# A change to a kernel

A Trainium2 kernel in Tile. Each change is traced through the code before it is run; then its result is given, and at the end why.

## The inputs

From the reference program:

~~~python
D_MODEL = 1024
BATCH = 1
SEQ = 512
DEPTH = 1
PLE_DIM = 256
RET_HEADS = 4
RET_QK_DIM = 256
RET_V_DIM = 512
RET_CHUNK = 128
MLA_HEADS = 8
MLA_NOPE_DIM = 128
MLA_ROPE_DIM = 64
MLA_QK_DIM = MLA_NOPE_DIM + MLA_ROPE_DIM
MLA_V_DIM = 128
MLA_Q_LORA = 384
MLA_KV_LORA = 256
ATTN_BLOCK = 128
D_FF = 4 * D_MODEL
ROPE_BASE = 10000.0
RMS_EPS = 1e-6
RET_QK_W = RET_HEADS * RET_QK_DIM
RET_V_W = RET_HEADS * RET_V_DIM
MLA_V_W = MLA_HEADS * MLA_V_DIM
IN_SIZES = (RET_QK_W, RET_QK_W, RET_V_W, RET_V_W, MLA_Q_LORA, MLA_KV_LORA, MLA_ROPE_DIM, D_MODEL, D_MODEL)
IN_WIDTH = sum(IN_SIZES)
kernel_name = "hybrid_retention_mla_gated_block"
_drawn_inputs = setup_inputs
def setup_inputs(seed: int = 0) -> dict:
    key = jax.random.key(seed)
    ks = jax.random.split(key, 24)
    def dense(k, shape, fan_in):
        return jax.random.normal(k, shape, jnp.float32) * (fan_in ** -0.5)
    def gain(k, n):
        return 1.0 + 0.05 * jax.random.normal(k, (DEPTH, n), jnp.float32)
    x = jax.random.normal(ks[0], (BATCH, SEQ, D_MODEL), jnp.float32)
    p = jax.random.normal(ks[1], (DEPTH, BATCH, SEQ, PLE_DIM), jnp.float32)
    offset = jax.random.randint(ks[2], (BATCH, 1), 0, 1024, dtype=jnp.int32)
    positions = offset + jnp.arange(SEQ, dtype=jnp.int32)[None, :]
    return {
        "x": x,
        "p": p,
        "positions": positions,
        "norm_mix": gain(ks[3], D_MODEL),
        "w_in": dense(ks[4], (DEPTH, D_MODEL, IN_WIDTH), D_MODEL),
        "ret_norm": gain(ks[5], RET_V_W),
        "q_lat_norm": gain(ks[6], MLA_Q_LORA),
        "kv_lat_norm": gain(ks[7], MLA_KV_LORA),
        "w_uq": dense(ks[8], (DEPTH, MLA_Q_LORA, MLA_HEADS * MLA_QK_DIM), MLA_Q_LORA),
        "w_ukv": dense(ks[9], (DEPTH, MLA_KV_LORA, MLA_HEADS * (MLA_NOPE_DIM + MLA_V_DIM)), MLA_KV_LORA),
        "q_norm": gain(ks[10], MLA_QK_DIM),
        "k_norm": gain(ks[11], MLA_QK_DIM),
        "w_br": dense(ks[12], (DEPTH, RET_V_W, D_MODEL), RET_V_W),
        "w_bm": dense(ks[13], (DEPTH, MLA_V_W, D_MODEL), MLA_V_W),
        "w_o": dense(ks[14], (DEPTH, D_MODEL, D_MODEL), D_MODEL),
        "norm_mlp": gain(ks[15], D_MODEL),
        "w_up": dense(ks[16], (DEPTH, D_MODEL, D_FF), D_MODEL),
        "w_down": dense(ks[17], (DEPTH, D_FF, D_MODEL), D_FF),
        "norm_ple": gain(ks[18], D_MODEL),
        "w_ple_gate": dense(ks[19], (DEPTH, D_MODEL, D_MODEL), D_MODEL),
        "w_ple": dense(ks[20], (DEPTH, PLE_DIM, D_MODEL), PLE_DIM),
    }
def setup_inputs(seed=0):
    import zlib
    import numpy as np
    out = dict(_drawn_inputs(seed))
    spreads = {}
    factors = {'ret_norm': 14.997,
     'q_lat_norm': 8.0,
     'kv_lat_norm': 8.0,
     'q_norm': 8.0,
     'k_norm': 8.0,
     'norm_ple': 61.116,
     'norm_mlp': 3.755}
    for name, (base, spread) in spreads.items():
        noise = np.random.default_rng([zlib.crc32(name.encode()), seed]).standard_normal(out[name].shape)
        drawn = base * np.exp(spread * noise) if base else spread * noise
        out[name] = __import__('jax').numpy.asarray(drawn.astype(out[name].dtype))
    for name, factor in factors.items():
        out[name] = (out[name] * factor).astype(out[name].dtype)
    return out
~~~

## The kernel

This version passes the check below.

~~~python
from contextlib import ExitStack
import numpy as np
import concourse.bass as bass
import concourse.tile as tile
from concourse import mybir
from concourse._compat import with_exitstack
F32 = mybir.dt.float32
F32R = mybir.dt.float32r
I32 = mybir.dt.int32
AF = mybir.ActivationFunctionType
ALU = mybir.AluOpType
AX = mybir.AxisListType
P = 128
S = 512
D = 1024
RH, RQK, RV = 4, 256, 512
MH, NOPE, ROPE, VD = 8, 128, 64, 128
QL, KVL = 384, 256
QKD = NOPE + ROPE
DFF = 4096
EPS = 1e-6
O_RQ, O_RK, O_RV, O_RG, O_CQ, O_CKV, O_KR, O_GR, O_GM = 0, 1024, 2048, 4096, 6144, 6528, 6784, 6848, 7872
G_MIX, G_RET, G_QL, G_KVL, G_QN, G_QA, G_QB, G_KN, G_KR, G_MLP, G_PLE, G_N = (
    0, 8, 24, 27, 29, 30, 31, 32, 33, 34, 42, 50)
C_ID, C_MASK, C_IND, C_INVR, C_INVM, C_SGN, C_N = 0, 128, 256, 260, 261, 262, 263
NDYN, NW, NRAW, AHEAD = 63, 3, 3, 1
def _tiles(w, rows, cols):
    m = w[rows][:, cols]
    nk = m.shape[0] // P
    return m.reshape(nk, P, m.shape[1]).transpose(1, 0, 2).reshape(P, nk * m.shape[1])
def _rng(a, n):
    return np.arange(a, a + n)
def chunk_specs():
    spec = {}
    def add(key, name, rows, cols):
        spec[key] = (len(rows) // P * len(cols), lambda w: _tiles(w[name], rows, cols))
    half = ROPE // 2
    cat = np.concatenate
    kr = cat([_rng(O_KR, half), _rng(O_KR + half, half), _rng(O_KR + half, half), _rng(O_KR, half)])
    first = cat([_rng(O_CKV, KVL), kr])
    full = _rng(0, D)
    for k in range(8):
        add(("a1", k), "w_in", _rng(k * P, P), first)
    for n in range(3):
        add(("cq", n), "w_in", full, _rng(O_CQ + n * P, P))
    for h in range(MH):
        spec["kq", h] = (2 * P + 3 * P, lambda w, h=h: cat([
            _tiles(w["w_ukv"], _rng(0, KVL), _rng(h * 256, P)), _tiles(w["w_uq"], _rng(0, QL), _rng(h * QKD, P))], axis=1))
    for p in range(4):
        add(("v", p), "w_ukv", _rng(0, KVL), cat([_rng(h * 256 + P, P) for h in (2 * p, 2 * p + 1)]))
    for gq in range(2):
        ac = cat([_rng((4 * gq + i) * QKD + NOPE, half) for i in range(4)])
        add(("qr", gq), "w_uq", _rng(0, QL), cat([ac, ac + half]))
    for n in range(8):
        add(("gr", n), "w_in", full, _rng(O_GR + n * P, P))
        for k in range(2):
            add(("gm", n, k), "w_in", _rng(k * S, S), _rng(O_GM + n * P, P))
        for key, name in (("bm", "w_bm"), ("o", "w_o"), ("pg", "w_ple_gate")):
            add((key, n), name, full, _rng(n * P, P))
    for h in range(RH):
        for key, o in (("rq", O_RQ), ("rk", O_RK)):
            for n in range(2):
                if h:
                    add((key, h, n), "w_in", full, _rng(o + h * RQK + n * P, P))
                else:
                    for k in range(2):
                        add((key, h, n, k), "w_in", _rng(k * S, S), _rng(o + h * RQK + n * P, P))
        for k in range(4):
            add(("rv", h, k), "w_in", _rng(2 * k * P, 2 * P), _rng(O_RV + h * RV, RV))
            add(("rg", h, k), "w_in", full, _rng(O_RG + h * RV + k * P, P))
            add(("br", h, k), "w_br", _rng(h * RV, RV), _rng(2 * k * P, 2 * P))
    for gg in range(2):
        for n in range(16):
            add(("up", gg, n), "w_up", full, _rng((16 * gg + n) * P, P))
        for n in range(8):
            for k in range(2):
                add(("dn", gg, n, k), "w_down", _rng((16 * gg + 8 * k) * P, D), _rng(n * P, P))
    for n in range(2):
        add(("ple", n), "w_ple", _rng(0, 256), _rng(4 * n * P, 4 * P))
    return spec
def constants():
    c = np.zeros((P, C_N), np.float32)
    c[:, C_ID:C_ID + P] = np.eye(P)
    c[:, C_MASK:C_MASK + P] = np.where(np.tril(np.ones((P, P))) > 0, 0.0, -1e30)
    for i in range(4):
        c[32 * i:32 * i + 32, C_IND + i] = 1.0
    c[:, C_INVR] = 10000.0 ** (-np.arange(128, dtype=np.float64) / 128)
    c[:, C_INVM] = np.tile(10000.0 ** (-np.arange(32, dtype=np.float64) / 32), 4)
    c[64:96, C_SGN] = -1.0
    c[96:128, C_SGN] = 1.0
    log_g = np.log1p(-np.exp2(-5.0 - np.arange(RH)))
    diff = (np.arange(640) - 128)[None, :] - np.arange(P)[:, None]
    dec = np.where(diff >= 0, np.exp(np.maximum(diff, 0)[None] * log_g[:, None, None]), 0.0) * RQK ** -0.5
    return c, dec.astype(np.float32)
@with_exitstack
def trunk_layer(ctx: ExitStack, tc: tile.TileContext, xT, pT, pos, gains, const, decay, wstream, outT):
    nc = tc.nc
    cpool = ctx.enter_context(tc.tile_pool(name="cpool", bufs=1))
    dyn = ctx.enter_context(tc.tile_pool(name="dyn", bufs=NDYN))
    wpool = ctx.enter_context(tc.tile_pool(name="wpool", bufs=NW))
    small = ctx.enter_context(tc.tile_pool(name="small", bufs=3))
    psum = ctx.enter_context(tc.tile_pool(name="psum", bufs=8, space=bass.MemoryType.PSUM))
    TT, STT, TS = nc.vector.tensor_tensor, nc.vector.scalar_tensor_tensor, nc.vector.tensor_scalar
    ACT = nc.scalar.activation
    def MM(*a, **k):
        return tc.keep_in_program_order(nc.tensor.matmul(*a, **k))
    def T(name, dtype=F32):
        return dyn.tile([P, S], dtype, tag="t", name=name)
    def B(name):
        return psum.tile([P, S], F32, tag="ps", name=name)
    def sm(name, m=4, keep=False):
        return small.tile([P, m], F32, tag=name if keep else f"s_{name}", name=name, bufs=1 if keep else 2)
    cst = cpool.tile([P, C_N], F32, tag="cst", name="cst")
    gn = cpool.tile([P, G_N], F32, tag="gn", name="gn")
    ones = cpool.tile([P, 32], F32, tag="ones", name="ones")
    maskr = cpool.tile([P, 3 * P], F32R, tag="maskr", name="maskr")
    identr = cpool.tile([P, P], F32R, tag="identr", name="identr")
    ath = cpool.tile([P, 1408], F32R, tag="ath", name="ath")
    atl = cpool.tile([P, 1408], F32R, tag="atl", name="atl")
    ident = cst[:, C_ID:C_ID + P]
    def g(col):
        return gn[:, col:col + 1]
    def at(j):
        o, n = ((640, 512), (256, 384), (1152, 256), (0, 256))[j]
        return ath[:, o:o + n], atl[:, o:o + n]
    spec = chunk_specs()
    offset, o = {}, 0
    for key, (width, _) in spec.items():
        offset[key] = o
        o += P * width
    steps, wt = [], {}
    def step(key, fn, *args):
        steps.append((key, fn, args))
    def load_chunk(key):
        width, o = spec[key][0], offset[key]
        nm = "_".join(str(x) for x in key)
        raw = wpool.tile([P, width], F32, tag="wraw", name="wr_" + nm, padded_shape=[P, 1024], bufs=NRAW)
        nc.sync.dma_start(raw, wstream[o:o + P * width].rearrange("(p c) -> p c", p=P))
        hi = wpool.tile([P, width], F32R, tag="whi", name="wh_" + nm, padded_shape=[P, 1024])
        lo = wpool.tile([P, width], F32R, tag="wlo", name="wl_" + nm, padded_shape=[P, 1024])
        ACT(hi, raw, AF.Copy)
        TT(lo, raw, hi.bitcast(F32), op=ALU.subtract)
        wt[key] = (hi, lo)
    def run_steps():
        order = list(dict.fromkeys(k for k, _, _ in steps if k is not None))
        assert set(order) == set(spec), set(order) ^ set(spec)
        rank = {k: i for i, k in enumerate(order)}
        loaded = len(wt)
        for key, fn, args in steps:
            if key is not None:
                while loaded < min(len(order), rank[key] + 1 + AHEAD):
                    load_chunk(order[loaded])
                    loaded += 1
                fn(wt[key], *args)
            else:
                fn(*args)
    def mm3(ps, stat, mov, first, last):
        (sh, sl), (mh, ml) = stat, mov
        MM(ps, sl, mh, start=first, stop=False)
        MM(ps, sh, ml, start=False, stop=False)
        MM(ps, sh, mh, start=False, stop=last)
    def cut(pair, a, n=P):
        return pair[0][:, a:a + n], pair[1][:, a:a + n]
    def split(src, name, scale=None, hi=None, lo=None):
        hi = T(name + "h", F32R) if hi is None else hi
        lo = T(name + "l", F32R) if lo is None else lo
        if scale is None:
            ACT(hi, src, AF.Copy)
            TT(lo, src, hi.bitcast(F32), op=ALU.subtract)
        else:
            ACT(hi, src, AF.Copy, scale=scale)
            STT(lo, src, scale, hi.bitcast(F32), op0=ALU.mult, op1=ALU.subtract)
        return hi, lo
    def proj(ps, acts, w, base=0, stride=P, k0=0, k1=None):
        n = len(acts)
        for k in range(k0, n if k1 is None else k1):
            mm3(ps, cut(w, base + (k - k0) * stride), acts[k], k == 0, k == n - 1)
        return ps
    def rsqrt(y, a, m):
        t = sm(f"nt{m}", m)
        TS(y.bitcast(I32), a.bitcast(I32), 1, None, op0=ALU.logical_shift_right)
        TS(y.bitcast(I32), y.bitcast(I32), -1, 0x5F3759DF, op0=ALU.mult, op1=ALU.add)
        for _ in range(3):
            TT(t, y, y, op=ALU.mult)
            STT(t, t, -0.5, a, op0=ALU.mult, op1=ALU.mult)
            STT(y, t, 1.5, y, op0=ALU.add, op1=ALU.mult)
    def stats(st, sq, rows=P, mov=None, first=True, last=True):
        mov = ones[0:rows, 0:1] if mov is None else mov
        for b in range(4):
            MM(st[:, b], sq[0:rows, b * P:b * P + P], mov, start=first and b == 0, stop=last and b == 3,
               skip_group_check=True)
    def blocks(ps, c):
        return ps[:, 0:4 * c].rearrange("p (b c) -> p b c", c=c)
    def bcast(ps, col):
        for b in range(4):
            MM(ps[:, b * P:b * P + P], col(b).to_broadcast((P, P)), ident, is_transpose=True, start=b == 0,
               stop=b == 3, skip_group_check=True)
        return ps
    V = {}
    nc.scalar.dma_start(gn, gains)
    posi = dyn.tile([P, S], I32, tag="t", name="posi")
    nc.gpsimd.dma_start(cst, const)
    nc.gpsimd.dma_start(posi, pos.partition_broadcast(P))
    xs, xg = [], []
    for k in range(8):
        t = T(f"x{k}")
        nc.sync.dma_start(t, xT[:, k])
        xs.append(t)
        if k < 3:
            load_chunk(("a1", k))
            xg.append(split(t, f"xg{k}", g(G_MIX + k)))
    nc.vector.memset(ones, 1.0)
    nc.vector.memset(ath[:, 0:P].bitcast(F32), 0.0)
    nc.vector.memset(atl[:, 0:P].bitcast(F32), 0.0)
    nc.vector.memset(maskr.bitcast(F32), 0.0)
    def first_products(w, k):
        if k == 0:
            V["pA"] = [B(f"pA{n}") for n in range(3)]
        if k >= 3:
            xg.append(split(xs[k], f"xg{k}", g(G_MIX + k)))
        for n in range(3):
            mm3(V["pA"][n], cut(w, n * P), xg[k], k == 0, k == 7)
        ACT(xs[k], xs[k], AF.Square)
        if k:
            TT(xs[0], xs[0], xs[k], op=ALU.add)
    def latent_kv():
        V["ckv"] = [split(V["pA"][n], f"ckv{n}", g(G_KVL + n)) for n in range(2)]
        sq = [T(f"sqkv{n}") for n in range(2)]
        for n in range(2):
            ACT(sq[n], V["pA"][n], AF.Square)
        sqk, kz = T("sqkr"), T("kz")
        ACT(sqk[0:ROPE], V["pA"][2][0:ROPE], AF.Square)
        ACT(kz, V["pA"][2], AF.Copy, scale=g(G_KR))
        TT(sq[0], sq[0], sq[1], op=ALU.add)
        V.update(sqkv=sq[0], sqkr=sqk, kz=kz)
    def latent_q(w, n):
        ps = proj(B(f"pcq{n}"), xg, w)
        V.setdefault("cq", []).append(split(ps, f"cq{n}", g(G_QL + n)))
        sq = T(f"sqcq{n}")
        ACT(sq, ps, AF.Square)
        if n:
            TT(V["sqcq"], V["sqcq"], sq, op=ALU.add)
        else:
            V["sqcq"] = sq
    def mean_rsqrt(name, st, n):
        a, r = sm(name + "a"), sm(name, keep=True)
        TS(a, st.rearrange("p b c -> p (b c)"), 1.0 / n, EPS, op0=ALU.mult, op1=ALU.add)
        rsqrt(r, a, 4)
        return r, a
    def x_stats():
        st = blocks(B("stx"), 1)
        stats(st, xs[0])
        V["rx"], _ = mean_rsqrt("rx", st, D)
        V["rx2"] = sm("rx2", keep=True)
        TT(V["rx2"], V["rx"], V["rx"], op=ALU.mult)
    def kv_stats():
        rx, rx2 = V["rx"], V["rx2"]
        pr = bcast(B("prx"), lambda b: rx[:, b:b + 1])
        V["rbc"] = T("rbc")
        ACT(V["rbc"], pr, AF.Copy)
        ps = B("stkv")
        st = blocks(ps, 2)
        stats(st[:, :, 0:1], V["sqkv"], last=False)
        stats(st[:, :, 1:2], V["sqkr"], ROPE, first=False)
        akv, rkv, rho = sm("akv"), sm("rkv"), sm("rho", keep=True)
        TT(akv, st[:, :, 0], rx2, op=ALU.mult)
        TS(akv, akv, 1.0 / KVL, EPS, op0=ALU.mult, op1=ALU.add)
        rsqrt(rkv, akv, 4)
        TT(rho, akv, rkv, op=ALU.mult)
        TT(rkv, rkv, rx, op=ALU.mult)
        V["f2"], V["f1"] = (sm(n, 16, keep=True).rearrange("p (b c) -> p b c", c=4) for n in ("f2", "f1"))
        V["skr"] = sm("skr", keep=True)
        for i in range(2):
            TT(V["f2"][:, :, i], rkv, rkv, op=ALU.mult)
            nc.vector.tensor_copy(V["f1"][:, :, i], rkv)
        TT(V["skr"], st[:, :, 1], rx2, op=ALU.mult)
        V["rho"] = rho
    def q_stats():
        st = blocks(B("stcq"), 1)
        stats(st, V["sqcq"])
        acq, rcq = sm("acq"), sm("rcq")
        TT(acq, st[:, :, 0], V["rx2"], op=ALU.mult)
        TS(acq, acq, 1.0 / QL, EPS, op0=ALU.mult, op1=ALU.add)
        rsqrt(rcq, acq, 4)
        TT(rcq, rcq, V["rx"], op=ALU.mult)
        for i in (2, 3):
            TT(V["f2"][:, :, i], rcq, rcq, op=ALU.mult)
            TS(V["f1"][:, :, i], rcq, QKD ** -0.5, None, op0=ALU.mult)
    def trig(name, posf, inv):
        ang, kf, c_, s_ = T(name + "a"), T(name + "k"), T(name + "c"), T(name + "s")
        TS(ang, posf, inv, None, op0=ALU.mult)
        TS(kf, ang, 1.0 / (2 * np.pi), 12582912.0, op0=ALU.mult, op1=ALU.add)
        TS(kf, kf, 12582912.0, None, op0=ALU.subtract)
        rest = 2 * np.pi
        for bits in (7, 7, 7, 0):
            e = np.floor(np.log2(rest))
            part = float(np.float32(rest))
            if bits:
                part = float(np.floor(rest / 2.0 ** (e - bits + 1)) * 2.0 ** (e - bits + 1))
            STT(ang, kf, -part, ang, op0=ALU.mult, op1=ALU.add)
            rest -= part
        TS(ang, ang, 3.1415925, -3.1415925, op0=ALU.min, op1=ALU.max)
        return ang, c_, s_
    def mask_parts():
        ACT(maskr[:, P:2 * P], cst[:, C_MASK:C_MASK + P], AF.Copy)
        ACT(identr, ident, AF.Copy)
    def sincos(ang, c_, s_):
        tc.keep_in_program_order(ACT(s_, ang, AF.Sin))
        tc.keep_in_program_order(ACT(c_, ang, AF.Sin, scale=0.5))
        ACT(c_, c_, AF.Square)
        TS(c_, c_, -2.0, 1.0, op0=ALU.mult, op1=ALU.add)
        return c_, s_
    def angles():
        posf = T("posf")
        nc.vector.tensor_copy(posf, posi)
        V["posf"] = posf
        V["am"] = trig("tm", posf, cst[:, C_INVM:C_INVM + 1])
    def tables():
        V["cm"], V["sn"] = sincos(*V["am"])
    def ret_angles():
        V["ar"] = trig("tr", V["posf"], cst[:, C_INVR:C_INVR + 1])
    def ret_sincos():
        V["cr"], V["sr"] = sincos(*V["ar"])
    def ret_tables():
        for key in ("cr", "sr"):
            TT(V[key], V[key], V["rbc"], op=ALU.mult)
    def rotary_key():
        prh = bcast(B("prho"), lambda b: V["rho"][:, b:b + 1])
        t1, t2, kr, kz = T("t1"), T("t2"), T("krot"), V["kz"]
        TT(t1[0:64], kz[0:64], V["cm"][0:64], op=ALU.mult)
        STT(t2[0:64], kz[64:128], cst[64:128, C_SGN:C_SGN + 1], V["sn"][64:128], op0=ALU.mult, op1=ALU.mult)
        TT(t1[0:64], t1[0:64], t2[0:64], op=ALU.add)
        TT(kr[0:64], t1[0:64], prh[0:64], op=ALU.mult)
        TT(kr[64:128], t1[0:64], prh[0:64], op=ALU.mult)
        V["kp"] = split(kr, "kp")
    H = [dict() for _ in range(MH)]
    zm, mo = [None] * 8, [None] * MH
    def kq_head(w, h):
        for key, acts, base, gain in (("k", V["ckv"], 0, G_KN), ("q", V["cq"], 2 * P, G_QN)):
            ps = proj(B(f"p{key}{h}"), acts, w, base)
            H[h][key] = split(ps, f"{key}{h}", g(gain))
            H[h]["sq" + key] = T(f"sq{key}{h}")
            ACT(H[h]["sq" + key], ps, AF.Square)
    def value_pair(w, p):
        v = []
        for bb in range(2):
            ps = B(f"pv{p}{bb}")
            hi, lo = T(f"v{p}{bb}h", F32R), T(f"v{p}{bb}l", F32R)
            for i in range(2):
                b = 2 * bb + i
                for k in range(2):
                    c = slice(i * 256, i * 256 + 256)
                    mm3(ps[:, c], cut(V["ckv"][k], b * P), cut(w, k * 256, 256), k == 0, k == 1)
            for i in range(2):
                b = 2 * bb + i
                c = slice(i * 256, i * 256 + 256)
                v.append(split(ps[:, c], None, V["f1"][:, b, 0:1], hi=hi[:, c], lo=lo[:, c]))
        H[2 * p]["v"] = [cut(x, 0) for x in v]
        H[2 * p + 1]["v"] = [cut(x, P) for x in v]
    def query_rotary(w, gq):
        cm, sn = V["cm"], V["sn"]
        pa = proj(B(f"pqa{gq}"), V["cq"], w, 0, 2 * P)
        pb = proj(B(f"pqb{gq}"), V["cq"], w, P, 2 * P)
        sa, sb = T(f"sa{gq}"), T(f"sb{gq}")
        ACT(sa, pa, AF.Square)
        ACT(sb, pb, AF.Square)
        o1, o2, t1, t2 = T(f"o1{gq}"), T(f"o2{gq}"), T(f"qt1{gq}"), T(f"qt2{gq}")
        STT(o1, pa, g(G_QA), cm, op0=ALU.mult, op1=ALU.mult)
        STT(t2, pa, g(G_QA), sn, op0=ALU.mult, op1=ALU.mult)
        STT(t1, pb, g(G_QB), sn, op0=ALU.mult, op1=ALU.mult)
        STT(o2, pb, g(G_QB), cm, op0=ALU.mult, op1=ALU.mult)
        TT(o1, o1, t1, op=ALU.subtract)
        TT(o2, o2, t2, op=ALU.add)
        TT(sa, sa, sb, op=ALU.add)
        h1, l1 = split(o1, f"qr1{gq}")
        h2, l2 = split(o2, f"qr2{gq}")
        for i in range(4):
            t = dyn.tile([P, S], F32R, tag="qp", name=f"qp{gq}{i}", bufs=6)
            for j, srct in enumerate((h1, h2, l1, l2)):
                nc.sync.dma_start(t[32 * j:32 * j + 32].bitcast(F32), srct[32 * i:32 * i + 32].bitcast(F32))
            H[4 * gq + i]["qp"] = t
        V["sa"] = sa
    def rotary_stats(gq):
        st = blocks(B(f"sqr{gq}"), 4)
        stats(st, V["sa"], mov=cst[:, C_IND:C_IND + 4])
        for i in range(2):
            ad = sm(f"ad{i}", 16).rearrange("p (b c) -> p b c", c=4)
            for c in range(2):
                nc.vector.tensor_copy(ad[:, :, c], V["skr"])
            TT(ad[:, :, 2:4], st[:, :, 2 * i:2 * i + 2], V["f2"][:, :, 2:4], op=ALU.mult)
            V["ad", 2 * gq + i] = ad
    def pair_sums(p):
        ps = B(f"sums{p}")
        for i, (h, key) in enumerate(((2 * p, "sqk"), (2 * p + 1, "sqk"), (2 * p, "sqq"), (2 * p + 1, "sqq"))):
            MM(ps[32 * i:32 * i + 32], ones, H[h][key], start=True, stop=True, tile_position=(0, 32 * i),
               skip_group_check=True)
        V["sums", p] = T(f"sums{p}")
        ACT(V["sums", p], ps, AF.Copy)
    def pair_stats(p):
        sums, ps = V["sums", p], B(f"st{p}")
        for b in range(4):
            MM(ps[:, b * P:b * P + P], sums[:, b * P:b * P + P], ident, is_transpose=True, start=b == 0, stop=b == 3,
               skip_group_check=True)
        st = ps.rearrange("p (b c r) -> p b c r", b=4, r=32)[:, :, :, 0]
        a, r, nsc = sm("ha", 16), sm("hr", 16), sm("nsc", 8)
        ab, rb = (t.rearrange("p (b c) -> p b c", c=4) for t in (a, r))
        nb = nsc.rearrange("p (b c) -> p b c", c=2)
        TT(ab, st, V["f2"], op=ALU.mult)
        TT(ab, ab, V["ad", p], op=ALU.add)
        TS(a, a, 1.0 / QKD, EPS, op0=ALU.mult, op1=ALU.add)
        rsqrt(r, a, 16)
        TT(rb, rb, V["f1"], op=ALU.mult)
        TS(nb, rb[:, :, 2:4], -1.0, None, op0=ALU.mult)
        for i in range(2):
            H[2 * p + i].update(rk=rb[:, :, i:i + 1], rq=rb[:, :, 2 + i:3 + i], nsc=nb[:, :, i])
    def head_factor(h):
        d = H[h]
        pb = bcast(B(f"pbk{h}"), lambda b: d["rk"][:, b])
        d["kf"] = T(f"kf{h}")
        ACT(d["kf"], pb, AF.Copy)
    def scores(h):
        d = H[h]
        (qh, ql), (kh, kl), (kph, kpl), qp = d["q"], d["k"], V["kp"], d["qp"]
        pr = wpool.tile([P, 1280], F32, tag="prob", name=f"p{h}", bufs=2)
        mx, ng, sums, rs = sm("mx"), sm("ng"), sm("sums"), sm("rs")
        cols = []
        for b in range(4):
            N, used = max(256, (b + 1) * P), (b + 1) * P
            bs = slice(b * P, b * P + P)
            ps = B(f"sc{h}{b}")
            MM(ps[:, 0:N], ql[:, bs], kh[:, 0:N], start=True, stop=False)
            MM(ps[:, 0:N], qh[:, bs], kl[:, 0:N], start=False, stop=False)
            MM(ps[:, 0:N], qp[:, bs], kpl[:, 0:N], start=False, stop=False)
            MM(ps[:, 0:N], qp[:, bs], kph[:, 0:N], start=False, stop=False)
            MM(ps[:, 0:N], qh[:, bs], kh[:, 0:N], start=False, stop=False)
            if b:
                MM(ps[:, N - 256:N], identr, maskr[:, 0:256], start=False, stop=True)
            else:
                MM(ps[:, 0:256], identr, maskr[:, P:P + 256], start=False, stop=True)
            o = b * (b + 1) // 2 * P
            p = pr[:, o:o + used]
            nc.vector.tensor_tensor_reduce(out=p, in0=ps[:, 0:used], in1=d["kf"][:, 0:used], scale=1.0, scalar=-3e38,
                                           op0=ALU.mult, op1=ALU.max, accum_out=mx[:, b:b + 1])
            cols.append(p)
        for b0, b1 in ((0, 2), (2, 4)):
            TT(ng[:, b0:b1], mx[:, b0:b1], d["nsc"][:, b0:b1], op=ALU.mult)
            for b in range(b0, b1):
                ACT(cols[b], cols[b], AF.Exp, bias=ng[:, b:b + 1], scale=d["rq"][:, b], accum_out=sums[:, b:b + 1])
            nc.vector.reciprocal(rs[:, b0:b1], sums[:, b0:b1])
            for b in range(b0, b1):
                TS(cols[b], cols[b], rs[:, b:b + 1], None, op0=ALU.mult)
        d["p"] = cols
    def transposes(h):
        pr = H[h]["p"]
        for nm, js, dst in (("a", (3, 1), 128), ("b", (0,), 640), ("c", (2,), 1152)):
            ps = B(f"pt{h}{nm}")
            o = 0
            for j in js:
                for b in range(j, 4):
                    MM(ps[:, o:o + P], pr[b][:, j * P:j * P + P], ident, is_transpose=True, start=o == 0,
                       stop=j == js[-1] and b == 3, skip_group_check=True)
                    o += P
            split(ps[:, 0:o], None, hi=ath[:, dst:dst + o], lo=atl[:, dst:dst + o])
    def attend(h):
        ps = B(f"mo{h}")
        for j in range(4):
            N = max(256, (4 - j) * P)
            mm3(ps[:, S - N:S], H[h]["v"][j], at(j), j == 0, j == 3)
        mo[h] = T(f"mo{h}")
        ACT(mo[h], ps, AF.Copy)
    gate_ps = {}
    def gate_m(w, n, half):
        if half == 0:
            gate_ps[n] = B(f"gm{n}")
        proj(gate_ps[n], xg, w, k0=4 * half, k1=4 * half + 4)
        if half == 1:
            zm[n] = T(f"zm{n}")
            TT(zm[n], gate_ps[n], V["rbc"], op=ALU.mult)
    def mo_split(h):
        mo[h] = split(mo[h], f"mos{h}")
    def branch_m(w, n):
        ps = proj(B(f"bm{n}"), mo, w)
        tc.keep_in_program_order(ACT(zm[n], zm[n], AF.Sigmoid))
        TT(zm[n], zm[n], ps, op=ALU.mult)
    ret, sgr, mixed = [None] * 8, [None] * 8, [None] * 8
    R = [dict(rog=[None] * 4, og=[]) for _ in range(RH)]
    def ret_qk(w, h, key, n, half=None):
        d = R[h]
        if half is None:
            ps = proj(B(f"{key}{h}{n}"), xg, w)
        else:
            if half == 0:
                d["half"] = B(f"{key}{h}{n}")
            ps = proj(d["half"], xg, w, k0=4 * half, k1=4 * half + 4)
            if half == 0:
                return
        a, b = T(f"{key}a{h}{n}"), T(f"{key}b{h}{n}")
        TT(a, ps, V["cr"] if n == 0 else V["sr"], op=ALU.mult)
        TT(b, ps, V["sr"] if n == 0 else V["cr"], op=ALU.mult)
        if n == 0:
            d[key] = (a, b)
        else:
            a0, b0 = d[key]
            TT(a0, a0, a, op=ALU.subtract)
            TT(b0, b0, b, op=ALU.add)
            d[key] = (split(a0, f"{key}x{h}"), split(b0, f"{key}y{h}"))
    def ret_v(w, h, kk):
        d = R[h]
        if kk == 0:
            d["pv"] = [B(f"rv{h}{b}") for b in range(4)]
        for k in range(2):
            for b in range(4):
                mm3(d["pv"][b], cut(xg[2 * kk + k], b * P), cut(w, k * 512, 512), kk + k == 0, kk == 3 and k == 1)
        if kk == 3:
            d["v"] = [split(d["pv"][b], f"rv{h}{b}", V["rx"][:, b:b + 1]) for b in range(4)]
    def ret_scores(h):
        d = R[h]
        dec = cpool.tile([P, 640], F32, tag="dec", name=f"dec{h}")
        tc.keep_in_program_order(nc.sync.dma_start(dec, decay[h]))
        for j in range(4):
            N = max(256, (4 - j) * P)
            ps = B(f"rs{h}{j}")
            for c in range(2):
                mm3(ps[:, 0:N], cut(d["rk"][c], j * P), cut(d["rq"][c], S - N, N), c == 0, c == 1)
            s32 = T(f"s{h}{j}")
            d0 = P + S - N - j * P
            TT(s32[:, 0:N], ps[:, 0:N], dec[:, d0:d0 + N], op=ALU.mult)
            split(s32[:, 0:N], None, hi=at(j)[0], lo=at(j)[1])
    def ret_attend(h):
        d = R[h]
        for m in range(4):
            ps = B(f"ro{h}{m}")
            for j in range(4):
                N = max(256, (4 - j) * P)
                mm3(ps[:, S - N:S], cut(d["v"][j], m * P), at(j), j == 0, j == 3)
            t, sq = T(f"og{h}{m}"), T(f"sqo{h}{m}")
            ACT(t, ps, AF.Copy, scale=g(G_RET + 4 * h + m))
            d["og"].append(t)
            ACT(sq, ps, AF.Square)
            if m:
                TT(d["sq"], d["sq"], sq, op=ALU.add)
            else:
                d["sq"] = sq
    def ret_stats(h):
        st = blocks(B(f"so{h}"), 1)
        stats(st, R[h]["sq"])
        R[h]["r"], _ = mean_rsqrt(f"ro{h}", st, RV)
    def ret_factor(h):
        r = R[h]["r"]
        R[h]["bc"] = bcast(B(f"pbo{h}"), lambda b: r[:, b:b + 1])
        for m in range(4):
            TT(R[h]["og"][m], R[h]["og"][m], R[h]["bc"], op=ALU.mult)
    def ret_gate(w, h, m):
        ps = proj(B(f"rg{h}{m}"), xg, w)
        z, sg = T(f"z{h}{m}"), T(f"sg{h}{m}")
        TT(z, ps, V["rbc"], op=ALU.mult)
        tc.keep_in_program_order(ACT(sg, z, AF.Sigmoid))
        TT(z, z, sg, op=ALU.mult)
        R[h]["rog"][m] = z
    def ret_gated(h):
        d = R[h]
        for m in range(4):
            TT(d["og"][m], d["og"][m], d["rog"][m], op=ALU.mult)
            d["rog"][m] = split(d["og"][m], f"rog{h}{m}")
    def branch_r(w, h, half):
        for i in range(2):
            n = 2 * half + i
            ps = proj(B(f"br{h}{n}"), R[h]["rog"], w, i * P, 2 * P)
            if h == 0:
                ret[n] = T(f"ret{n}")
                ACT(ret[n], ps, AF.Copy)
            else:
                TT(ret[n], ret[n], ps, op=ALU.add)
    def gate_r(w, n):
        ps = proj(B(f"gr{n}"), xg, w)
        sgr[n] = T(f"gr{n}")
        TT(sgr[n], ps, V["rbc"], op=ALU.mult)
        ACT(sgr[n], sgr[n], AF.Sigmoid)
    def mix(n):
        TT(ret[n], ret[n], sgr[n], op=ALU.mult)
        TT(ret[n], ret[n], zm[n], op=ALU.add)
        mixed[n] = split(ret[n], f"mix{n}")
    x2, x2g, x3g, pw = [], [], [], []
    f = [[], []]
    def square_sum(key, t, name):
        sq = T(name)
        ACT(sq, t, AF.Square)
        if key in V:
            TT(V[key], V[key], sq, op=ALU.add)
        else:
            V[key] = sq
    def out_proj(w, n):
        t = T(f"xr{n}")
        nc.sync.dma_start(t, xT[:, n])
        ps = proj(B(f"wo{n}"), mixed, w)
        TT(t, t, ps, op=ALU.add)
        x2.append(t)
        x2g.append(split(t, f"x2g{n}", g(G_MLP + n)))
        square_sum("sq2", t, f"sq2{n}")
    def token_stats(name, key):
        st = blocks(B("st" + name), 1)
        stats(st, V[key])
        V["r" + name], _ = mean_rsqrt("r" + name, st, D)
    def token_factor(name):
        pb = bcast(B("pb" + name), lambda b: V["r" + name][:, b:b + 1])
        V["bc" + name] = T("bc" + name)
        ACT(V["bc" + name], pb, AF.Copy)
    up_ps = {}
    def up(w, gg, n):
        up_ps[gg, n] = proj(B(f"up{gg}{n}"), x2g, w)
    def up_out(gg, n):
        u = T(f"u{gg}{n}")
        STT(u, up_ps[gg, n], 0.0, V["bcx2"], op0=ALU.max, op1=ALU.mult)
        ACT(u, u, AF.Square)
        f[gg].append(split(u, f"f{gg}{n}"))
    def down(w, gg, n, k2):
        if k2 == 0:
            V["dn"] = B(f"dn{gg}{n}")
        ps = V["dn"]
        for k in range(8):
            mm3(ps, cut(w, k * P), f[gg][8 * k2 + k], k2 + k == 0, k2 == 1 and k == 7)
        if k2 == 1:
            TT(x2[n], x2[n], ps, op=ALU.add)
            if gg == 1:
                x3g.append(split(x2[n], f"x3g{n}", g(G_PLE + n)))
                square_sum("sq3", x2[n], f"sq3{n}")
    def ple_in():
        V["pp"] = []
        for k in range(2):
            t = T(f"p{k}")
            nc.sync.dma_start(t, pT[:, k])
            V["pp"].append(split(t, f"pp{k}"))
    def ple(w, half):
        for i in range(4):
            ps = proj(B(f"pw{half}{i}"), V["pp"], w, i * P, 4 * P)
            t = T(f"pw{half}{i}")
            ACT(t, ps, AF.Copy)
            pw.append(t)
    pg_ps = {}
    def ple_gate(w, n, cuts=1):
        N = S // cuts
        pg_ps[n] = []
        for c in range(cuts):
            ps = B(f"pg{n}{c}")
            for k in range(8):
                mm3(ps[:, 0:N], cut(w, k * P), cut(x3g[k], c * N, N), k == 0, k == 7)
            pg_ps[n].append(ps[:, 0:N])
    def ple_out(n):
        N = S // len(pg_ps[n])
        z = T(f"zg{n}")
        for c, ps in enumerate(pg_ps[n]):
            cs = slice(c * N, c * N + N)
            TT(z[:, cs], ps, V["bcx3"][:, cs], op=ALU.mult)
            ACT(z[:, cs], z[:, cs], AF.Sigmoid)
            TT(z[:, cs], z[:, cs], pw[n][:, cs], op=ALU.mult)
            TT(z[:, cs], z[:, cs], x2[n][:, cs], op=ALU.add)
            nc.sync.dma_start(outT[n * P:n * P + P, cs], z[:, cs])
    fillers = [(("gm", n, half), gate_m, n, half) for n in range(8) for half in range(2)]
    fillers.append((None, ret_tables))
    fillers += [((key, 0, n, half), ret_qk, 0, key, n, half) for key in ("rq", "rk") for n in range(2) for half in range(2)]
    def fill(n=1):
        for _ in range(n):
            if fillers and fillers[0][0] is None:
                step(*fillers.pop(0))
            if fillers:
                step(*fillers.pop(0))
    for k in range(8):
        step(("a1", k), first_products, k)
    step(None, latent_kv)
    step(("cq", 0), latent_q, 0)
    step(None, x_stats)
    step(None, angles)
    step(("cq", 1), latent_q, 1)
    step(None, kv_stats)
    step(None, tables)
    step(("cq", 2), latent_q, 2)
    fill(2)
    step(None, rotary_key)
    step(None, q_stats)
    step(("v", 0), value_pair, 0)
    step(("qr", 0), query_rotary, 0)
    step(("kq", 0), kq_head, 0)
    step(None, mask_parts)
    step(("kq", 1), kq_head, 1)
    step(None, rotary_stats, 0)
    fill(1)
    step(None, pair_sums, 0)
    step(None, ret_angles)
    fill(1)
    step(None, pair_stats, 0)
    step(None, ret_sincos)
    fill(2)
    step(None, head_factor, 0)
    step(None, head_factor, 1)
    for h in range(MH):
        p, more = h // 2, h + 2 < MH
        step(None, scores, h)
        if h % 2 == 0:
            if more:
                step(("kq", h + 2), kq_head, h + 2)
            else:
                fill(2)
            if h:
                step(None, attend, h - 1)
            if more:
                step(("kq", h + 3), kq_head, h + 3)
            else:
                fill(1)
            if h == 2:
                step(("qr", 1), query_rotary, 1)
            step(None, transposes, h)
            if h == 2:
                step(None, rotary_stats, 1)
            fill(1)
        else:
            if more:
                step(None, pair_sums, p + 1)
                step(("v", p + 1), value_pair, p + 1)
                step(None, pair_stats, p + 1)
            else:
                fill(1)
            step(None, attend, h - 1)
            fill(1)
            step(None, transposes, h)
            if more:
                step(None, head_factor, h + 1)
                step(None, head_factor, h + 2)
            fill(1)
        for i in range(3 if h >= 6 else 0):
            step(None, mo_split, 3 * (h - 6) + i)
    fill(1)
    step(None, attend, MH - 1)
    step(None, mo_split, MH - 2)
    fill(len(fillers))
    step(None, mo_split, MH - 1)
    for n in range(8):
        step(("bm", n), branch_m, n)
    for h in range(RH):
        for key in ("rq", "rk"):
            for n in range(2 if h else 0):
                step((key, h, n), ret_qk, h, key, n)
        for k in range(4):
            step(("rv", h, k), ret_v, h, k)
        step(None, ret_scores, h)
        gates = [(("rg", h, m), ret_gate, h, m) for m in range(4)]
        if h == 0:
            for _ in range(2):
                step(*gates.pop(0))
        else:
            for k in range(4):
                step(("br", h - 1, k), branch_r, h - 1, k)
        step(None, ret_attend, h)
        step(*gates.pop(0))
        step(None, ret_stats, h)
        step(*gates.pop(0))
        step(None, ret_factor, h)
        for gt in gates:
            step(*gt)
        step(None, ret_gated, h)
    for n in range(3):
        step(("gr", n), gate_r, n)
    for k in range(4):
        step(("br", RH - 1, k), branch_r, RH - 1, k)
        step(None, mix, 2 * k)
        for n in (2 * k + 3, 2 * k + 4):
            if n < 8:
                step(("gr", n), gate_r, n)
        step(None, mix, 2 * k + 1)
    for n in range(8):
        step(("o", n), out_proj, n)
    for gg in range(2):
        for n in range(16):
            step(("up", gg, n), up, gg, n)
            if (gg, n) == (0, 0):
                step(None, token_stats, "x2", "sq2")
            elif (gg, n) == (0, 1):
                step(None, token_factor, "x2")
                step(None, up_out, 0, 0)
                step(None, up_out, 0, 1)
            else:
                step(None, up_out, gg, n)
        if gg == 1:
            step(None, ple_in)
        for n in range(8):
            for k in range(2):
                step(("dn", gg, n, k), down, gg, n, k)
    step(("ple", 0), ple, 0)
    step(("pg", 0), ple_gate, 0)
    step(None, token_stats, "x3", "sq3")
    step(("ple", 1), ple, 1)
    step(None, token_factor, "x3")
    step(None, ple_out, 0)
    for n in range(1, 8):
        step(("pg", n), ple_gate, n, 2 if n == 7 else 1)
        step(None, ple_out, n)
    run_steps()
def _host(inputs):
    x = np.asarray(inputs["x"])[0]
    w = {k: np.asarray(inputs[k])[0] for k in ("w_in", "w_uq", "w_ukv", "w_br", "w_bm", "w_o", "w_up", "w_down", "w_ple_gate", "w_ple")}
    v = {k: np.asarray(inputs[k])[0] for k in ("norm_mix", "ret_norm", "q_lat_norm", "kv_lat_norm", "q_norm", "k_norm", "norm_mlp", "norm_ple")}
    def cols(a):
        return np.ascontiguousarray(a.reshape(-1, P).T)
    qa, qb = v["q_norm"][128:160], v["q_norm"][160:192]
    ka, kb = v["k_norm"][128:160], v["k_norm"][160:192]
    gains = np.concatenate([
        cols(v["norm_mix"]), cols(v["ret_norm"]), cols(v["q_lat_norm"]), cols(v["kv_lat_norm"]),
        v["q_norm"][:128, None], np.tile(qa, 4)[:, None], np.tile(qb, 4)[:, None],
        v["k_norm"][:128, None], np.concatenate([ka, kb, kb, ka])[:, None],
        cols(v["norm_mlp"]), cols(v["norm_ple"])], axis=1)
    const, dec = constants()
    stream = np.concatenate([fn(w).reshape(-1) for _, fn in chunk_specs().values()])
    return {
        "xT": np.ascontiguousarray(x.T.reshape(8, P, S).transpose(1, 0, 2)),
        "pT": np.ascontiguousarray(np.asarray(inputs["p"])[0, 0].T.reshape(2, P, S).transpose(1, 0, 2)),
        "pos": np.ascontiguousarray(np.asarray(inputs["positions"])[0]),
        "gains": np.ascontiguousarray(gains),
        "const": const,
        "decay": dec,
        "wstream": stream,
    }
def kernel(**inputs):
    import concourse.bacc as _bacc
    from concourse.bass_utils import run_bass_kernel_spmd as _run
    arrays = _host(inputs)
    nc = _bacc.Bacc("TRN2", target_bir_lowering=False, num_devices=1)
    args = [nc.dram_tensor(n, a.shape, mybir.dt.from_np(a.dtype), kind="ExternalInput").ap() for n, a in arrays.items()]
    args.append(nc.dram_tensor("outT", (D, S), F32, kind="ExternalOutput").ap())
    with tile.TileContext(nc) as tc:
        trunk_layer(tc, *args)
    r = _run(nc, [arrays], core_ids=[0])
    return np.ascontiguousarray(r.results[0]["outT"].T)[None]
~~~

## The check

Each version is built for the chip and then run in the instruction-level simulator with its race detector on. The run must end, and the outputs must be finite and agree with the reference within bounds. A version can fail by a data race, a semaphore race, a deadlock, NaN or inf, wrong values, a read of memory that it has not written, or a refusal by the build. The simulator fills memory that was never written with NaN and refuses most reads of bytes that still belong to an earlier tile. Tile gives a tile its slot at its first write; tiles of one tag take their slots in the order in which the code first writes them, while other ready work may be reordered; a deadlock over slots is found when the kernel is built. The race detector takes semaphore waits and drains, with what follows from them, as order. Queue order serves between TensorE's matmuls and transposes, except in the row-tile case below; on another engine it does not order a compute instruction's write after an earlier compute instruction's read, whatever the distance. It also counts as data races, when nothing orders them, two engines on one PSUM bank and 32-partition quadrant, reads included; two matmuls from different row tiles of one tiling mode into one bank and quadrant; and two Pool instructions in which different Q7 cores both read or both write the same 16 partitions, the cores being counted from each operand's start partition. A wait on an engine's compute instruction covers its earlier compute instructions. Most reads of SBUF or PSUM bytes last written under another tensor's name are refused, padding included.

## Change 1, to the kernel above

~~~diff
--- before.py
+++ after.py
@@ -23,7 +23,7 @@
 G_MIX, G_RET, G_QL, G_KVL, G_QN, G_QA, G_QB, G_KN, G_KR, G_MLP, G_PLE, G_N = (
     0, 8, 24, 27, 29, 30, 31, 32, 33, 34, 42, 50)
 C_ID, C_MASK, C_IND, C_INVR, C_INVM, C_SGN, C_N = 0, 128, 256, 260, 261, 262, 263
-NDYN, NW, NRAW, AHEAD = 63, 3, 3, 1
+NDYN, NW, NRAW, AHEAD, EARLY = 59, 3, 3, 1, 1
 def _tiles(w, rows, cols):
     m = w[rows][:, cols]
     nk = m.shape[0] // P
@@ -52,9 +52,12 @@
         ac = cat([_rng((4 * gq + i) * QKD + NOPE, half) for i in range(4)])
         add(("qr", gq), "w_uq", _rng(0, QL), cat([ac, ac + half]))
     for n in range(8):
-        add(("gr", n), "w_in", full, _rng(O_GR + n * P, P))
         for k in range(2):
             add(("gm", n, k), "w_in", _rng(k * S, S), _rng(O_GM + n * P, P))
+            if n < EARLY:
+                add(("gr", n, k), "w_in", _rng(k * S, S), _rng(O_GR + n * P, P))
+        if n >= EARLY:
+            add(("gr", n), "w_in", full, _rng(O_GR + n * P, P))
         for key, name in (("bm", "w_bm"), ("o", "w_o"), ("pg", "w_ple_gate")):
             add((key, n), name, full, _rng(n * P, P))
     for h in range(RH):
@@ -571,12 +574,22 @@
                 ACT(ret[n], ps, AF.Copy)
             else:
                 TT(ret[n], ret[n], ps, op=ALU.add)
-    def gate_r(w, n):
-        ps = proj(B(f"gr{n}"), xg, w)
+    def gate_r(w, n, half=None):
+        if half is None:
+            ps = proj(B(f"gr{n}"), xg, w)
+        else:
+            if half == 0:
+                gate_ps["r", n] = B(f"gr{n}")
+            ps = proj(gate_ps["r", n], xg, w, k0=4 * half, k1=4 * half + 4)
+            if half == 0:
+                return
         sgr[n] = T(f"gr{n}")
         TT(sgr[n], ps, V["rbc"], op=ALU.mult)
-        ACT(sgr[n], sgr[n], AF.Sigmoid)
+        if half is None:
+            ACT(sgr[n], sgr[n], AF.Sigmoid)
     def mix(n):
+        if n < EARLY:
+            ACT(sgr[n], sgr[n], AF.Sigmoid)
         TT(ret[n], ret[n], sgr[n], op=ALU.mult)
         TT(ret[n], ret[n], zm[n], op=ALU.add)
         mixed[n] = split(ret[n], f"mix{n}")
@@ -658,6 +671,7 @@
     fillers = [(("gm", n, half), gate_m, n, half) for n in range(8) for half in range(2)]
     fillers.append((None, ret_tables))
     fillers += [((key, 0, n, half), ret_qk, 0, key, n, half) for key in ("rq", "rk") for n in range(2) for half in range(2)]
+    fillers += [(("gr", n, half), gate_r, n, half) for n in range(EARLY) for half in range(2)]
     def fill(n=1):
         for _ in range(n):
             if fillers and fillers[0][0] is None:
@@ -683,13 +697,13 @@
     step(None, mask_parts)
     step(("kq", 1), kq_head, 1)
     step(None, rotary_stats, 0)
-    fill(1)
+    fill(2)
     step(None, pair_sums, 0)
     step(None, ret_angles)
     fill(1)
     step(None, pair_stats, 0)
     step(None, ret_sincos)
-    fill(2)
+    fill(3)
     step(None, head_factor, 0)
     step(None, head_factor, 1)
     for h in range(MH):
@@ -709,9 +723,9 @@
             if h == 2:
                 step(("qr", 1), query_rotary, 1)
             step(None, transposes, h)
+            fill(1)
             if h == 2:
                 step(None, rotary_stats, 1)
-            fill(1)
         else:
             if more:
                 step(None, pair_sums, p + 1)
@@ -757,12 +771,12 @@
         for gt in gates:
             step(*gt)
         step(None, ret_gated, h)
-    for n in range(3):
+    for n in range(EARLY, EARLY + 2):
         step(("gr", n), gate_r, n)
     for k in range(4):
         step(("br", RH - 1, k), branch_r, RH - 1, k)
         step(None, mix, 2 * k)
-        for n in (2 * k + 3, 2 * k + 4):
+        for n in (EARLY + 2 * k + 2, EARLY + 2 * k + 3):
             if n < 8:
                 step(("gr", n), gate_r, n)
         step(None, mix, 2 * k + 1)
~~~

### Trace

1. Hunks in order.
- `NDYN ... = 59, 3, 3, 1, 1`: pool `dyn`, tag "t", drops from 63 slots of 2 KiB to 59, and `EARLY` is 1.
- `chunk_specs`: `("gr", 0)` becomes `("gr", 0, 0)` and `("gr", 0, 1)`, 4 row tiles x 128 = 512 columns each; other `gr` chunks keep 1024.
- `gate_r`: a half form with `gate_ps["r", n]`, one bank over two steps; its sigmoid moves to `mix`.
- `fillers`: two `gr` entries appended.
- `fill(1)`->`fill(2)`, `fill(2)`->`fill(3)`: two more gate halves before the head loop.
- h even: `fill(1)` moves ahead of `rotary_stats`.
- Tail: `gr` starts at `EARLY`; the loop indices shift.

2. Do the keys still match the spec? `assert set(order) == set(spec)` needs every chunk used. Fillers are 16 gm halves, `ret_tables`, 8 rq/rk halves and 2 gr halves; `fill(len(fillers))` empties the list. The tail issues gr 1, 2, then for k = 0..3 the pairs (3,4), (5,6), (7,8), (9,10) cut by `n < 8`, so 1..7. Row ranges `_rng(k * S, S)` match `k0=4 * half`, with `proj` using `(k - k0) * stride`. This closes.

3. Is `sgr[n]` ready at each `mix`? mix 0 uses the early tile; mix 1 and 2 use gr 1, 2; mix 3 follows gr 3; mix 7 follows gr 7, issued at k = 2. For n = 0 the sigmoid runs once, in `mix`; for the others once, in `gate_r`. The half-0 pass starts the bank (`k == 0`), half 1 stops it (`k == n - 1`), and nothing else writes that bank meanwhile. Values stay the same.

4. Which filler lands where? Before the loop: 2 + 2 + 1 + 3 = 8 halves, so zm0..zm3 exist. h=0 takes gm(4,0); h=1 takes gm(4,1), which makes zm4, and gm(5,0); h=2 takes gm(5,1). Before the change only 6 halves preceded the loop, so zm0..zm3 existed at h=2. The new version holds one more tile there, with four fewer slots.

5. Live "t" tiles, first trips. After `q_stats`: xg 16, ckv 4, cq 6, rbc, posf, cm, sn, zm0, kp 2 = 33. `value_pair` 0 adds 4 (37). `query_rotary` 0 leaves `sa` (38). `kq_head` 0 and 1 add 6 each: hi, lo and square, for k and q (50). `rotary_stats` 0 frees `sa` (49), zm1 (50), `pair_sums` trades 4 squares for one (47). `ret_angles` swaps posf for an angle (47), `pair_stats` frees the sums (46), `ret_sincos` swaps the angle for two (47). zm2, zm3 (49), kf0, kf1 (51).

6. h=0: `scores` releases k0, q0 (4) and kf0 (46); kq 2 and 3 add 12 (58). That fits in 59. h=1: `scores` frees 5 (53), pair sums give 50, `value_pair` 1 54, `pair_stats` 53, mo0 54, zm4 55, kf2 and kf3 57.

7. h=2: `scores` frees 5 (52), kq 4 adds 6 (58), `attend` 1 releases v pair 0 (54) and mo1 makes 55. Then `kq_head` 5: k hi 56, k lo 57, sqk 58, q hi 59. The q lo tile is the sixtieth. Cross-check by name: xg 16, ckv 4, cq 6, rbc 1, cm/sn 2, cr/sr 2, kp 2, zm 5, v pair 1 4, k3/q3 4, kf3 1, mo 2, kq 4 6 = 55, plus four from kq 5. The counts agree.

8. Can reordered work free a slot? Slots go in first-write order: q5 lo, sqq5, then `sa`, `sb`, `o1`. Matmuls need no "t" slot, so PE can go on through `keep_in_program_order`: `query_rotary` 1 projections, transposes of head 2 (into `ath`/`atl`), gm(5,1) into its open bank. Next is `step(None, rotary_stats, 1)`, whose `stats(st, V["sa"], ...)` reads `sa`. That tile stands behind q5 lo and sqq5 in the slot order, so PE stops there.

9. Who would release one of the 59? k3, q3, kf3 end in `scores` 3; k4 and q4 in `scores` 4; k5 and q5 hi in `scores` 5; the squares of heads 4 and 5 in `pair_sums` 2; v pair 1 in `attend` 2 and 3; zm in `mix`; mo0/mo1 in `mo_split` and later. Each of these waits on matmuls after `rotary_stats` 1, and `MM` keeps matmuls in program order. xg, ckv, cq, kp, cr, sr, rbc have later readers still; cm and sn are read by `query_rotary` 1 itself, whose products need slots. Nothing remains that can free a slot.

10. Does this count contradict the passing version? There 60 tiles are live after kq 5; `sa` and `sb` make 62 and `o1` 63. Then `TT(sa, sa, sb, op=ALU.add)` is ready, frees `sb`, `rotary_stats` 1 runs and PE goes on to `scores` 3 and `pair_sums` 2, which free more. So 62 are the least it needs, and 63 suffice. The new version needs 61 + 2 = 63 at the same place and has 59. Swapping `fill(1)` ahead of `rotary_stats` does not help: `zm5` queues behind the same blocked tile, and its bank stays held.

11. Remaining places. Space falls by 4 x 2 KiB per partition, so no room problem. The new operands are the same kinds: matmul to PSUM, VectorE with one PSUM input, ScalarE in place in SBUF. No unwritten read was found.

12. Weighing: keys, indices and values hold. The slot shortage in `dyn` at `kq_head` 5 with h=2 is met on any schedule that keeps slot order and matmul order, and lacks four slots, not one. The forecast is a deadlock over slots found when the kernel is built. The remaining doubt is a miscount of four tiles.

Verdict before the run: it deadlocks (chance of passing: 7 in 100).

### Result

The version deadlocked.

~~~text
DeadlockException: Deadlock detected!
Tile q5l_1447 (needed by I-1449, InstTensorScalarPtr from kernel.py::175) is waiting for a slot of tag 't' of pool 'dyn' (bufs=59); all of that tag's slots are held by ckv0h_277, ckv0l_278, ckv1h_281, ckv1l_282, cq0h_325, cq0l_326, cq1h_398, cq1l_399, cq2h_483, cq2l_484, k3h_1046, k3l_1047, k4h_1380, k4l_1381, k5h_1430, k5l_1431, kf3_1297, kph_542, kpl_543, mo0_1244, mo1_1415, q3h_1062, q3l_1063, q4h_1396, q4l_1397, q5h_1446, rbc_410, sqk4_1384, sqk5_1434, sqq4_1400, tmc_357, tms_358, trc_818, trs_819, v10h_1169, v10l_1170, v11h_1188, v11l_1189, xg0h_89, xg0l_90, xg1h_101, xg1l_102, xg2h_113,  [cut]
Tile wh_kq_6_1767 (needed by I-1769, InstActivation from kernel.py::144) is waiting for a slot of tag 'whi' of pool 'wpool' (bufs=3); all of that tag's slots are held by wh_gm_6_0_1631, wh_gm_6_1_1715, wh_v_2_1542.
Tile wr_v_3_1938 (needed by I-1939, InstDMACopy from kernel.py::141) is waiting for a slot of tag 'wraw' of pool 'wpool' (bufs=3); all of that tag's slots are held by wr_gm_7_0_1884, wr_kq_6_1765, wr_kq_7_1834.
If the tiles on a line above must be live at the same time, raise bufs= for their tag or give some of them another tag.
  line 842, in kernel: with tile.TileContext(nc) as tc:
~~~

## Trying a fix

Step 7 found this fault. The message's 'q5l_1447' is the sixtieth tile at `kq_head` 5, against `bufs=59`. `sqq5`, `sa` and `sb` then bring the need to 63. The lowered `NDYN` is the faulty line; the early fills can stay.

~~~diff
--- before.py
+++ after.py
@@ -24,5 +24,5 @@
     0, 8, 24, 27, 29, 30, 31, 32, 33, 34, 42, 50)
 C_ID, C_MASK, C_IND, C_INVR, C_INVM, C_SGN, C_N = 0, 128, 256, 260, 261, 262, 263
-NDYN, NW, NRAW, AHEAD, EARLY = 59, 3, 3, 1, 1
+NDYN, NW, NRAW, AHEAD, EARLY = 63, 3, 3, 1, 1
 def _tiles(w, rows, cols):
     m = w[rows][:, cols]
~~~

With 63 slots `sb` takes the last one; `TT(sa, sa, sb, op=ALU.add)` needs none, frees one for `o1`, and `rotary_stats` 1 can follow. The retention peak is 61: 44 tiles kept, 8 of queries and keys, 8 of values and one `s32`. The MLP peak is 58. The passing version already fitted 63 slots in SBUF. The risk is the missing spare slot at `query_rotary` 1, where `TT` must pass the waiting `o1`. Chance of passing: 88 in 100.

The patched version passed the check.

The run confirms that 63 slots let the early gate fills stand. The patch cures the fault for the check; the patched version was not run on a chip. It gives up the change's saving of four slots, and whether 60 to 62 would do is untested. "The MLP peak is 58" is false: in `down` of `gg` 1, at `n` 6, 8 `x2`, 32 `f`, 4 `pp`, 14 `x3g` and 2 square tiles make 60, still within 63.

## Why change 1 failed

The deciding rule is that tiles of one tag take their slots in first-write order, so everything first written after a blocked tile waits too. It comes from the check's text; the shortage comes from the message. Before the change, the kernel had 63 slots and held one `zm` tile fewer at `kq_head` 5, which left one slot beyond `sa` and `sb`. The `whi` and `wraw` lines likely only follow from the stall.

On a chip. The build stops while the instructions are being ordered, so no program exists and nothing reaches a chip.

The trace in hindsight. The forecast of a deadlock was right, and by the real cause. Steps 6 and 7 decided it, and the printed holders agree with the count in step 7. Steps 8 and 9 then show the circle, and no printed holder contradicts them.

The result settles the doubt in step 12 about a miscount of four tiles. The passing version supports step 10 in that 63 slots suffice there; that 62 is the original kernel's least, and 60 to 62 after the change, are not run. Step 10 also assumes that `TT(sa, sa, sb, op=ALU.add)` may run early. No message shows it, but the pass of the patched version supports it: by the count, `sa` and `sb` fill the 63 slots, and `o1` has to wait for the one that this instruction frees.

To carry over. When a change lowers a pool's `bufs` or moves work that holds its tiles earlier, count the tag's live tiles at each stage, and check whether whatever would free a slot waits for the blocked first write, through slot order, matmul order or data.
